# A change to a kernel

A Trainium2 kernel in raw Bass. Each change is traced through the code before it is run; then its result is given, and at the end why.

## The inputs

From the reference program:

~~~python
D_MODEL = 1024
BATCH = 1
SEQ = 512
DEPTH = 2
H_A = 8
D_A = 64
H_I = 4
D_I = 64
TOPK_MAX = 256
H_B = 4
D_B = 64
D_FF = 2816
CONV_W = 3
PLE_DIM = 256
ROPE_THETA = 10000.0
Q_BLOCK = 128
EPS = 1e-6
W_A = H_A * D_A
W_B = H_B * 2 * D_B
N_IN = W_A + D_A + D_A + H_I * D_I + D_I + H_I + 2 * (H_B * 2 * D_B) + W_B + 2 * D_MODEL
DEPTH_2 = 1
CHUNK = 64
N_PREV_CHUNKS = 8
BAND = (N_PREV_CHUNKS + 1) * CHUNK
HEAD_DIM = 64
N_HEADS_ATTN = 8
N_HEADS_RWKV = 8
D_ATTN = N_HEADS_ATTN * HEAD_DIM
D_RWKV = N_HEADS_RWKV * HEAD_DIM
REL_CLIP = 128
DECAY_LORA = 64
AAA_LORA = 64
MV_LORA = 32
GATE_LORA = 160
N_GROUPS = 4
EXPERTS_PER_GROUP = 8
N_EXPERTS = N_GROUPS * EXPERTS_PER_GROUP
TOP_K_IN_GROUP = 2
D_EXPERT = 256
D_PLE = 256
DEEPNORM_ALPHA = (2 * DEPTH_2) ** 0.25
DEEPNORM_BETA = (8 * DEPTH_2) ** -0.25
LN_EPS = 1e-5
GN_EPS = 64e-5
NEG_INF = -1e30
Q0 = 0
K0 = D_ATTN
V0 = 2 * D_ATTN
RW0 = 3 * D_ATTN
RW_COLS = 3 * D_RWKV + DECAY_LORA + AAA_LORA + GATE_LORA
def setup_inputs(seed=0):
    out = dict(first_inputs(seed))
    for name, value in second_inputs(seed + 1).items():
        if name != "x":
            out[name + "_2"] = value
    return out
def setup_inputs(seed=0):
    import zlib
    import numpy as np
    out = dict(_drawn_inputs(seed))
    spreads = {}
    factors = {'g_qa': 5.098,
     'g_ka': 5.593,
     'lam_q1': 2.971,
     'lam_k2': 2.721,
     'g_ple_norm': 3.547,
     'rel_bias_2': 44.139,
     'decay_up_2': 6.228,
     'aaa_base_2': 8.0,
     'k_k_2': 200.0,
     'k_a_2': 8.0,
     'r_k_2': 3.493,
     'gn_g_2': 30.923,
     'gn_b_2': 78.153,
     'router_grp_bias_2': 6.672,
     'router_exp_bias_2': 22.042}
    for name, (base, spread) in spreads.items():
        noise = np.random.default_rng([zlib.crc32(name.encode()), seed]).standard_normal(out[name].shape)
        drawn = base * np.exp(spread * noise) if base else spread * noise
        out[name] = __import__('jax').numpy.asarray(drawn.astype(out[name].dtype))
    for name, factor in factors.items():
        out[name] = (out[name] * factor).astype(out[name].dtype)
    return out
~~~

## The kernel

This version passes the check below. Parts that the changes do not touch are left out, as marked.

~~~python
import math
from contextlib import ExitStack
import numpy as np
import concourse.bass as bass
from concourse import mybir
F32 = mybir.dt.float32
F32R = mybir.dt.float32r
I32 = mybir.dt.int32
ALU = mybir.AluOpType
ACT = mybir.ActivationFunctionType
AX = mybir.AxisListType
E = mybir.EngineType
# ... lines 13 to 73 left out
def small_columns():
# ... lines 75 to 81 left out
    for name, n in (("lnig", 8), ("lnib", 8), ("mu", 15), ("dbase", 4), ("abase", 4), ("kk", 4), ("ka", 4),
# ... lines 83 to 86 left out
class Signal:
    def __init__(self, sem, events, step=1):
        self.sem, self.step, self.order, self.sent = sem, step, list(events), 0
        self.value = {e: step * (i + 1) for i, e in enumerate(self.order)}
    def __call__(self, event):
        return self.sem, self.value[event]
    def inc(self, ins, event):
        assert self.order[self.sent] == event, (event, self.order[self.sent])
        self.sent += 1
        ins.then_inc(self.sem, self.step)
# ... lines 97 to 99 left out
    def inc(self, ins):
        self.n += 1
        ins.then_inc(self.sem, 1)
    def __call__(self):
        return self.sem, self.n
class Banks:
# ... lines 106 to 111 left out
        assert key not in self.at, key
        self.uses[b] += 1
        self.at[key] = (b, self.uses[b])
    def ap(self, key):
        return self.aps[self.at[key][0]]
# ... lines 117 to 121 left out
    def first(self, key):
# ... lines 123 to 125 left out
    def full(self, key):
        b, n = self.at[key]
        return self.full_of[b], n
    def filled(self, ins, key):
        ins.then_inc(self.full_of[self.at[key][0]], 1)
    def empty(self, key):
        b, n = self.at[key]
        return self.free_of[b], n
    def emptied(self, ins, key):
        ins.then_inc(self.free_of[self.at[key][0]], 1)
def program(nc, A, out, sizes, cparts, stop=None):
    sp, n_small = small_columns()
    n_const = A["consts"].shape[1]
    n_blocks = len(sizes)
    with ExitStack() as ctx:
# ... lines 141 to 179 left out
        def K(name, j=None):
            a, b = sp[name]
            return sml[:, a:b] if j is None else sml[:, a + j:a + j + 1]
# ... lines 183 to 205 left out
        bank = Banks(aps, [sem(f"full{i}") for i in range(8)], [sem(f"free{i}") for i in range(8)])
        block_end = {}
        PREP_BANKS = ["lowd", "lowa", "kksum", "kkspread", "bonus", "X00", "X01", "tB", "tK", "tV", "LR0", "LR1", "MK0", "MK1"]
# ... lines 209 to 296 left out
        def plan_attention(m):
            jobs = jobs_of(m)
            n_s, n_p, g = 0, 0, 0
            for s in range(len(jobs) + 6):
# ... lines 301 to 303 left out
                while 8 * g < pieces_by(m, s):
# ... lines 305 to 310 left out
                    else:
                        bank.plan(("gate", 2, g - 3), (g - 3) % 2)
                        block_end[gate_block((g - 3) // 2)] = ("gate", 2, g - 3)
# ... lines 314 to 317 left out
                if values_at(jobs, s) and jobs[values_at(jobs, s)[0]][2] == 0:
                    kind, ti, _ = jobs[values_at(jobs, s)[0]]
# ... lines 320 to 330 left out
        def plan_ffn(li):
# ... lines 332 to 334 left out
            for c, cn in enumerate(FCH):
                for _ in range(cn // 2):
# ... lines 337 to 355 left out
        def rk_block(j):
            return SECOND + (9, 13, 16, 19)[j]
        def gate_block(b):
            return SECOND + (8, 11, 12, 15, 18, 21, 22, 23)[b]
        STEPS = (18, 28, 28, 28, 28)
# ... lines 361 to 368 left out
        def gate_blocks_half(stage, step):
            return [b for b in range(GATE_TILES[stage] // 2, GATE_TILES[stage + 1] // 2)
                    if gate_pieces(stage, step - 1) < 16 * (b - GATE_TILES[stage] // 2) + 8 <= gate_pieces(stage, step)]
# ... lines 372 to 374 left out
        def plan_recurrence():
            ring = 0
            for stage in range(5):
                j = stage
                if j < 4:
                    for i in range(3):
                        bank.plan(("rkv", j, i), 2 + ring % 4)
                        ring += 1
                        block_end[rk_block(j) + i // 2] = ("rkv", j, i)
# ... lines 384 to 386 left out
                for g in range(GATE_TILES[stage], GATE_TILES[stage + 1]):
                    bank.plan(("gate", 2, g), g % 2)
                    block_end[gate_block(g // 2)] = ("gate", 2, g)
# ... lines 390 to 396 left out
        def plan_router():
# ... lines 398 to 404 left out
            for i, name in enumerate(("rank", "count", "basis", "owner", "place")):
# ... lines 406 to 502 left out
        pmul = Signal(sem("pmul"), [(m, k) for m in range(2) for k in range(8)])
        ple_h = Signal(sem("ple_h"), pmul.order)
        bias_in, bias_ok = sem("bias_in"), sem("bias_ok")
        h_out, h_back, y_out = sem("h_out"), sem("h_back"), sem("y_out")
# ... lines 507 to 515 stand in the diff
        y_in = [sem(f"y_in{i}") for i in range(4)]
        xab_hi = Signal(sem("xab_hi"), [("a", i) for i in range(4)] + [("b", i) for i in range(4)])
        xab_lo = Signal(sem("xab_lo"), xab_hi.order)
        moe_c, zeroed = sem("moe_c"), sem("zeroed")
        lg_copy, tok_out = sem("lg_copy"), sem("tok_out")
# ... lines 521 to 586 left out
        WDX, GDX = S_(5), [S_(6), S_(8)]
        omu = tz(152, 15)
        hm = (C("blk")[:, 0:1], C("blk")[:, 64:65])
        LORA, SCAN_MASK, KSQ, S2, E1, E3 = [S_(0), S_(1)], S_(2), S_(3), S_(4), S_(5), S_(6)
# ... lines 591 to 596 left out
        class Place:
            def __init__(self, j):
                ca = cparts["cos"][0]
                flat = hT[:, :, :].rearrange("p k n -> p (k n)")
                if j % 2 == 0:
                    AR, two, three, self.BV, room, self.st = (A_(5632, 1024), A_(6656, 1024), A_(7680, 1536), A_(9216, 512),
                                                              A_(9728, 4096), A_(13824, 256))
                else:
                    AR, two, three, self.BV, room, self.st = (A_(0, 1024), A_(1024, 1024), cst[:, ca:ca + 1536],
# ... lines 606 to 612 left out
                self.rT, self.kT, self.vT, self.lw, self.cc, self.aT, self.kkT, self.tm = cells(room, 8)
                self.YT = self.Bt
                self.S = [self.st[:, 0:128], self.st[:, 128:256]]
                self.PC = tz(168 + 8 * (j % 2), 8)
                self.kcols = tz(184, 8)
                self.gcols = tz(192, 8)
        places = [Place(j) for j in range(4)]
# ... lines 620 to 647 left out
        a_, _ = cparts["cos"]
# ... lines 649 to 654 left out
        class Experts:
            def __init__(self):
# ... lines 657 to 661 left out
                self.number = {p: n for n, p in enumerate(self.parts)}
# ... lines 663 to 689 left out
        def R(a, n, x=None):
            return RO[:, a:a + n] if x is None else RO[:, a:a + n].rearrange("p (x y) -> p x y", x=x)
        lg, lgT = R(0, 144, 4), ar[0:36, 12288:12800]
        xn = A3(8192, 4, 1024)
        cm = A_(MOEC, A["moec"].shape[1])
        before, count_to = cm[:, 0:128], cm[:, 128:192]
# ... lines 696 to 698 left out
        gd, oab, extra, owned = R(152, 16, 4), R(608, 128, 4), R(736, 8), R(744, 1)
        dd = R(220, 4)
# ... lines 701 to 711 left out
        def tensor_engine(pe):
            def opened(key, b=bank):
                if not b.first(key):
# ... lines 715 to 718 left out
            def tile(key, w, c, xs, fresh=None):
                ps = opened(key)
                h, l = w
                for i, (k, hi, lo) in enumerate(xs):
                    if fresh:
                        pe.wait_ge(*fresh(k))
# ... lines 725 to 728 left out
            def two_tiles(keys, w, fresh):
                ps = [opened(key) for key in keys]
                h, l = w
                for k, hi, lo in xs:
                    pe.wait_ge(*fresh(k))
                    for i, key in enumerate(keys):
# ... lines 735 to 804 left out
            def linear(name, n0, n_tiles, fresh=None):
                for i in range(n_tiles):
# ... lines 807 to 809 left out
                    tile((name, i), weights(n0 + i // 2, 256), c, xs, fresh if i == 0 else None)
            def first_projections(li):
# ... lines 812 to 823 left out
                for s in range(21):
# ... lines 825 to 871 left out
                    if t is not None:
                        if is_key(t):
# ... lines 874 to 879 left out
                            a, _ = cparts["hbr"]
# ... lines 881 to 904 left out
            def low_and_gates():
# ... lines 906 to 911 left out
                yield from gates(2, gate_block)
            beside2 = low_and_gates()
            def attention(m):
                todo = jobs[m]
                beside = gates(m, lambda b: PER_LAYER * m + 11 + b) if m < 2 else beside2
                for s in range(len(todo) + 6):
                    pair = products_at(todo, s)
                    if pair:
# ... lines 920 to 930 left out
                        for out, (i, e) in zip(ps, pair):
                            q, k, _ = qk_of(m, i, e)
                            mm = pe.matmul(out[:, 0:wide(ti)], q, k, start=True, stop=True)
                            bank.filled(mm, ("qk", m, i, e))
                    for _ in range(fill(m, s)):
                        next(beside)
# ... lines 937 to 1017 left out
            def embed(m, n0):
                def some(i0, i1):
# ... lines 1020 to 1024 left out
                    _, h, l = p_of(m)
# ... lines 1026 to 1118 left out
        def vector_engine(dve):
            cut = [0]
            def cuts_to(n):
                while cut[0] <= min(n, n_blocks - 1):
                    i = cut[0]
                    k = sizes[i]
                    dve.wait_ge(*w_hi(i))
                    w_lo.inc(dve.tensor_tensor(wl[:, i % 3, 0:k], raw[:, i % 3, 0:k], wh[:, i % 3, 0:k].bitcast(F32),
                                               ALU.subtract), i)
                    cut[0] += 1
# ... lines 1129 to 1292 left out
            def rope(li, t):
                dst = head_at(t)
# ... lines 1295 to 1313 left out
            def attention(m, pick):
                todo = jobs[m]
                for s in range(len(todo) + 6):
                    for n in cuts_at(m, s):
                        cuts_to(n)
                    if s < len(todo):
                        kind, ti, h = todo[s]
                        for e in range(2 if kind == "b" else 1):
                            key = ("qk", m, s, e)
                            n = wide(ti)
                            c, _, _ = unit(m, s, e)
                            dst = P2[s % 2] if e else p1_of(s)
# ... lines 1326 to 1330 left out
                            _, _, mask = qk_of(m, s, e)
# ... lines 1332 to 1371 left out
            def normalize(m, s):
                kind, ti, h = jobs[m][s]
                n = wide(ti)
                for e in range(2 if kind == "b" else 1):
                    _, c_sum, c_rec = unit(m, s, e)
# ... lines 1377 to 1384 left out
                s1, s2 = p1_of(s)[:, 0:n], P2[s % 2][:, 0:n]
# ... lines 1386 to 1522 left out
            dve.tensor_scalar(omu, K("mu"), -1.0, 1.0, ALU.mult, ALU.add).then_inc(mu_ok, 1)
# ... lines 1524 to 1538 left out
            def tail():
                def center(r, ti, src, dst):
# ... lines 1541 to 1548 left out
                    v.inc(dve.scalar_tensor_tensor(out=dst, in0=src, scalar=lcol(r, ti, 2), in1=LN_G[r],
                                                   op0=ALU.add, op1=ALU.mult))
                def finish(r, ti, src, dst):
# ... lines 1552 to 1555 left out
                    v.inc(dve.reciprocal(col, col))
                    dve.wait_ge(*v())
                    normed.inc(dve.scalar_tensor_tensor(out=dst, in0=src, scalar=col, in1=LN_B[r], op0=ALU.mult, op1=ALU.add),
# ... lines 1559 to 1575 left out
                def low(ti):
                    for x_ in range(2):
                        key = ("flip", ti, x_)
                        kk = slice(4 * x_, 4 * x_ + 4)
                        dve.wait_ge(*xh(key))
                        bank.emptied(dve.tensor_tensor(XL[:, kk, tt(ti)], bank.ap(key).rearrange("p (k n) -> p k n", n=128),
                                                       XH[:, kk, tt(ti)].bitcast(F32), ALU.subtract), key)
# ... lines 1583 to 1614 left out
        def scalar_engine(act):
            cut = [0]
            def cuts_to(n):
                while cut[0] <= min(n, n_blocks - 1):
                    i = cut[0]
                    k = sizes[i]
                    act.wait_ge(*w_in[i % 3](i))
                    w_hi.inc(act.activation(wh[:, i % 3, 0:k], raw[:, i % 3, 0:k], ACT.Copy), i)
                    cut[0] += 1
            def square_of(r, k):
# ... lines 1625 to 1629 left out
                square.inc(act.activation(ACC if k == 0 else SQ[k % 2], hT[:, k, :], ACT.Square), (r, k))
# ... lines 1631 to 1648 left out
            def layer_norm(r, bname, j, split=True):
                for k in range(KT):
                    act.wait_ge(*(ctr((r, k)) if k < KT - 1 else bank.empty(("mean", r))))
                    csq.inc(act.activation(csq_at(r, k), hT[:, k, :], ACT.Square), (r, k))
# ... lines 1653 to 1656 left out
                if split:
                    for k in range(KT):
                        act.wait_ge(*u_ready(r, k))
                        xh.inc(act.activation(XH[:, k, :], U[k % 3], ACT.Identity, bias=K(bname, j + k)), (r, k))
            def first_projections(li):
# ... lines 1662 to 1669 left out
                for s in range(21):
# ... lines 1671 to 1675 left out
                    if s < 16:
# ... lines 1677 to 1680 left out
                        if s >= 3:
                            act.wait_ge(*bank.full(("win", li, s)))
                            hsq.inc(act.activation(HQ[s % 3], bank.ap(("win", li, s)), ACT.Square), (li, s))
# ... lines 1684 to 1703 left out
            def attention(m):
                todo = jobs[m]
                for s in range(len(todo) + 6):
                    for n in cuts_at(m, s):
                        cuts_to(n)
                    if s < len(todo):
                        kind, ti, h = todo[s]
                        n = wide(ti)
                        for e in range(2 if kind == "b" else 1):
                            dst = P2[s % 2] if e else p1_of(s)
                            c, c_sum, _ = unit(m, s, e)
                            act.wait_ge(*bank.empty(("qk", m, s, e)))
                            sexp.inc(act.activation(dst[:, 0:n], dst[:, 0:n], ACT.Exp, scale=-1.0, bias=c, accum_out=c_sum),
# ... lines 1717 to 1726 left out
                    if 0 <= s - 3 < len(todo) and todo[s - 3][2] == (3 if todo[s - 3][0] == "b" else 7):
                        kind, ti, _ = todo[s - 3]
# ... lines 1729 to 1731 left out
                        if kind == "b":
# ... lines 1733 to 1735 left out
                            bank.emptied(act.activation(TQ, bank.ap(key), ACT.Square), key)
# ... lines 1737 to 1762 left out
            def ffn(li):
# ... lines 1764 to 1766 left out
                for ci, cn in enumerate(FCH):
                    for j in range(0, cn, 2):
                        for which in range(2):
                            n += 1
                            for i in range(2):
# ... lines 1772 to 1778 left out
                                aff.inc(act.activation((FV if which else FG)[q % 2][i], bank.ap(key), ACT.Identity,
                                                       scale=K(f"cw2{li}", f), bias=K(f"cb{li}", f)), (li, q, which, i))
# ... lines 1781 to 1860 left out
            def tail():
# ... lines 1862 to 1864 left out
                def squares(r, ti):
                    act.wait_ge(*meaned((r, ti)))
                    spreadsq.inc(act.activation(JUNK, y2[r - 8][:, ti, :], ACT.Square, bias=lcol(r, ti, 2),
# ... lines 1868 to 1917 left out
        def sync_engine(sync):
            loaded = [0]
            def load_to(n):
                while loaded[0] <= min(n, n_blocks - 1):
# ... lines 1922 to 1924 left out
                    w_in[i % 3].inc(sync.dma_start(raw[:, i % 3, 0:sizes[i]], A["W"][i, :, 0:sizes[i]]), i)
# ... lines 1926 to 1939 left out
            def p_load(m, ready):
                for k in range(2):
                    sync.wait_ge(*ready)
                    sync.dma_start(S_(15 + k), A["pT"][m, :, k]).then_inc(p_in[k], 16)
# ... lines 1944 to 1948 left out
            for i in range(4):
                sync.dma_start(hT[:, 2 * i:2 * i + 2, :], A["xT"][:, 2 * i:2 * i + 2, :]).then_inc(x_in[i], 16)
            sync.dma_start(sml[:, :], A["small"]).then_inc(s_in, 16)
            sync.dma_start(cst[:, 0:512], A["consts"][:, 0:512]).then_inc(c_first, 16)
            load_to(0)
            sync.dma_start(cst[:, 512:n_const], A["consts"][:, 512:n_const]).then_inc(c_in, 16)
# ... lines 1955 to 1979 left out
        def tensor_recurrence(pe, opened, split, weights, xs, spread_heads, beside):
            def rkv(j):
                for i in range(3):
                    if i % 2 == 0:
                        split(rk_block(j) + i // 2)
                    h, l = weights(rk_block(j) + i // 2, 256 if i < 2 else 128)
                    c = slice(128 * (i % 2), 128 * (i % 2) + 128)
                    key = ("rkv", j, i)
# ... lines 1988 to 2004 left out
            def prep(j):
                p = places[j]
                lora = LORA[j % 2]
                pe.wait_ge(lora_in[j % 2], 16 * (j // 2 + 1))
                pe.wait_ge(*pa("wd"))
                for name, r0 in (("lowd", 0), ("lowa", 64)):
# ... lines 2011 to 2017 stand in the diff
                    mm = pe.matmul(ps[:, 2 * ti:2 * ti + 2], KSQ[:, tt(ti)], blk2, start=True, stop=True)
# ... lines 2019 to 2025 stand in the diff
                yield
                ps = [opened((f"X0{h}", j)) for h in range(2)]
                pe.wait_ge(*pv(("BK", j)))
                for c in range(8):
# ... lines 2030 to 2036 left out
                for name, src, ready in (("tB", p.aT, "aT2"), ("tK", p.kT, "kT3"), ("tV", p.vT, "kT3")):
                    ps = opened((name, j))
                    pe.wait_ge(*pv((ready, j)))
# ... lines 2040 to 2054 left out
                for m in (2, 4, 8, 16, 32):
                    pe.wait_ge(*pv((f"L{m}", j)))
# ... lines 2057 to 2065 left out
            def scan(j):
                p = places[j]
# ... lines 2068 to 2131 left out
                pe.wait_ge(*pa("gd1"))
# ... lines 2133 to 2136 left out
            for stage in range(5):
                fresh = rkv(stage) if stage < 4 else iter(())
                if stage == 0:
                    for _ in fresh:
                        pass
                ahead = prep(stage) if stage < 4 else iter(())
                behind = scan(stage - 1) if stage else iter(())
                for k in range(STEPS[stage]):
                    next(behind, None)
                    if stage == 0 or k >= 6:
                        next(ahead, None)
                    elif stage < 4:
                        for _ in range(4):
                            next(fresh)
                    for _ in range(gate_pieces(stage, k) - gate_pieces(stage, k - 1)):
                        next(beside)
        def scalar_low(act, i):
# ... lines 2154 to 2157 left out
            pa.inc(act.activation([WDX, *GDX][i][0:rows, :], bank.ap(("lo", i))[0:rows, :], ACT.Identity,
                                  scale=tz(164 + i)[0:rows, :]), f"lo{i}")
        def vector_low(dve, i):
            rows = 32 if i == 2 else 128
            dst = [WDX, *GDX][i][0:rows, :]
            dve.wait_ge(*pa(f"lo{i}"))
            bank.emptied(dve.scalar_tensor_tensor(out=dst[:, 1:T], in0=bank.ap(("lo", i))[0:rows, 0:T - 1],
                                                  scalar=K("mu", 12 + i)[0:rows, :], in1=dst[:, 1:T],
                                                  op0=ALU.mult, op1=ALU.add), ("lo", i))
        def scalar_recurrence(act, cuts_to, gate):
            def shifted(dst, key, col, event, rows=128):
                act.wait_ge(*bank.full(key))
                pa.inc(act.activation(dst, bank.ap(key)[0:rows, :], ACT.Identity, scale=tz(152 + col)[0:rows, :]), event)
            act.wait_ge(*bank.full(("acc", 2, "c", 3)))
            act.wait_ge(*bank.empty(("lo", 0)))
            act.activation(WD[64:128, :], WDX[64:128, :], ACT.Copy)
            pa.inc(act.activation(WD[0:64, :], WDX[0:64, :], ACT.Tanh), "wd")
            act.wait_ge(*bank.empty(("lo", 1)))
            pa.inc(act.activation(GD[:, 0, :], GDX[0], ACT.Sigmoid), "gd0")
            act.wait_ge(*bank.empty(("lo", 2)))
# ... lines 2178 to 2199 stand in the diff
                act.wait_ge(*pv(("tm", j)))
# ... lines 2201 to 2206 stand in the diff
                for name, dst in (("tB", p.Bn), ("tK", p.Kn), ("tV", p.Vn)):
                    key = (name, j)
                    act.wait_ge(*bank.full(key))
                    bank.emptied(act.activation(dst, bank.ap(key), ACT.Copy), key)
                yield
                yield
                yield
                for m in (2, 4, 8, 16, 32):
                    key = (f"i{m}a", j)
                    act.wait_ge(*bank.full(key))
                    bank.emptied(act.activation(p.T1, bank.ap(key), ACT.Copy), key)
                    yield
                    yield
            def scan(j):
                p = places[j]
# ... lines 2222 to 2234 left out
                sa.inc(act.activation(GSQ, p.YT, ACT.Square), ("gsq", j))
# ... lines 2236 to 2243 left out
                    xab_hi.inc(act.activation(XA[0][:, i, :], YB[i], ACT.Copy), ("a", i))
                    yield
                for i in range(3):
                    xab_hi.inc(act.activation(XB[0][:, i, :], yr[:, i, :], ACT.Copy), ("b", i))
                    yield
# ... lines 2249 to 2264 stand in the diff
            xab_hi.inc(act.activation(XB[0][:, 3, :], yr[:, 3, :], ACT.Copy), ("b", 3))
        def vector_recurrence(dve, cuts_to):
            for g_ in range(max(0, GATE_TILES[0] - 3), GATE_TILES[0]):
                dve.wait_ge(*gate_w[g_ % 4]((2, g_)))
            v.inc(dve.memset(SCAN_MASK, 1.0))
            dve.wait_ge(*v())
            v.inc(dve.memset(c8(SCAN_MASK)[:, :, 0:1], 0.0))
            def shifted(dst, key, col, event, rows=128):
                dve.wait_ge(*pa(event))
                bank.emptied(dve.scalar_tensor_tensor(out=dst[:, 1:T], in0=bank.ap(key)[0:rows, 0:T - 1],
                                                      scalar=K("mu", col)[0:rows, :], in1=dst[:, 1:T],
                                                      op0=ALU.mult, op1=ALU.add), key)
            def m8(name):
                return bc(C(name).unsqueeze(1), [128, 8, 64])
# ... lines 2279 to 2292 stand in the diff
                pv.inc(dve.tensor_tensor_scan(p.cc, SCAN_MASK, p.lw, 0.0, ALU.mult, ALU.add), ("cc", j))
# ... lines 2294 to 2301 stand in the diff
                pv.inc(dve.scalar_tensor_tensor(out=p.kT, in0=S2, scalar=1.0, in1=p.kT, op0=ALU.add, op1=ALU.mult), ("kT", j))
# ... lines 2303 to 2325 stand in the diff
                pv.inc(dve.tensor_tensor(p.Kt, p.kT, E3, ALU.mult), ("BK", j))
                yield
                dve.wait_ge(*pv(("BK", j)))
                pv.inc(dve.tensor_tensor(c8(E3), c8(E3), bc(p.PC.unsqueeze(2), [128, 8, 64]), ALU.mult), ("e3p", j))
# ... lines 2330 to 2335 stand in the diff
                    dve.wait_ge(*bank.full(key))
                    bank.emptied(dve.tensor_tensor(of_head(p.X, h), bank.ap(key)[:, 0:256].rearrange("p (c n) -> p c n", c=4),
                                                   bc(C("lv1").unsqueeze(1), [128, 4, 64]), ALU.mult), key)
                dve.wait_ge(*bank.empty(key))
                pv.inc(dve.tensor_tensor(c8(p.X), c8(p.X), m8("eye"), ALU.add), ("X", j))
                yield
                def masked(name, dst, h):
                    key = (f"{name}{h}", j)
                    dve.wait_ge(*bank.full(key))
                    bank.emptied(dve.tensor_tensor(of_head(dst, h), bank.ap(key).rearrange("p (c n) -> p c n", c=4), tri,
# ... lines 2346 to 2352 left out
                pv.inc(dve.tensor_tensor(c8(p.XT), p.LT, m8("lt1"), ALU.mult), ("XT1", j))
                dve.wait_ge(*pv(("XT1", j)))
                pv.inc(dve.tensor_tensor(c8(p.XT), c8(p.XT), m8("eye"), ALU.add), ("XT", j))
                pv.inc(dve.tensor_tensor(c8(p.Lm), p.LT, m8("lt2"), ALU.mult), ("L2", j))
                yield
                for m in (2, 4, 8, 16, 32):
                    if m < 32:
                        dve.wait_ge(*bank.full((f"i{m}a", j)))
                        pv.inc(dve.tensor_tensor(c8(p.Lm), p.LT, m8(f"lt{2 * m}"), ALU.mult), (f"L{2 * m}", j))
                    yield
                    for x, dst in (("b", p.X), ("c", p.XT)):
                        if x == "c" or m < 32:
                            key = (f"i{m}{x}", j)
                            dve.wait_ge(*bank.full(key))
                            dve.wait_ge(*pv(("XT", j)))
                            if m > 2:
                                dve.wait_ge(*bank.empty((f"i{m // 2}c", j)))
                            bank.emptied(dve.tensor_tensor(dst, dst, bank.ap(key), ALU.add), key)
                    yield
            def scan(j):
                p = places[j]
                for c in range(8):
# ... lines 2375 to 2381 left out
                    for h in range(2):
# ... lines 2383 to 2385 left out
                        if c:
                            ins = dve.scalar_tensor_tensor(out=S1[d], in0=S0[d], scalar=p.PC[hr:hr + 64, c:c + 1], in1=ps,
# ... lines 2388 to 2401 left out
                sv.inc(dve.reciprocal(p.gcols, p.gcols), ("grec", j))
# ... lines 2403 to 2405 left out
                bank.emptied(dve.scalar_tensor_tensor(out=p.YT, in0=p.YT, scalar=K("gng", j), in1=bank.ap(key),
                                                      op0=ALU.mult, op1=ALU.mult), key)
                dve.wait_ge(*bank.empty(key))
                sv.inc(dve.scalar_tensor_tensor(out=p.YT, in0=p.YT, scalar=K("gnb", j), in1=p.BV, op0=ALU.add, op1=ALU.add),
# ... lines 2410 to 2416 left out
            def low(dst, src, event):
                dve.wait_ge(*xab_hi(event))
                i = event[1]
                xab_lo.inc(dve.tensor_tensor(dst[1][:, i, :], src, dst[0][:, i, :].bitcast(F32), ALU.subtract), event)
            def ahead_of_branches():
                for i in range(4):
                    low(XA, YB[i], ("a", i))
                    yield
                for i in range(3):
                    low(XB, yr[:, i, :], ("b", i))
                    yield
# ... lines 2428 to 2443 stand in the diff
                sync.wait_ge(*hn((6, k)))
            sync.dma_start(ar[:, BI:BI + 4096], A["bias"]).then_inc(bias_in, 16)
            sync.dma_start(hsave, hT[:, :, :]).then_inc(h_out, 16)
            for g_ in range(GATE_TILES[0]):
                load_to(gate_block(g_ // 2) + 2 + g_ % 2)
# ... lines 2449 to 2452 left out
            for j in range(2):
                sync.dma_start(LORA[j][:, 0:384], A["lora"][j]).then_inc(lora_in[j], 16)
            for stage in range(5):
                if stage < 4:
                    load_to(rk_block(stage) + 1)
                for g_ in range(GATE_TILES[stage], GATE_TILES[stage + 1]):
                    load_to(gate_block(g_ // 2) + 2 + g_ % 2)
# ... lines 2460 to 2464 left out
                if stage in (1, 2):
                    sync.wait_ge(*bank.full(("gout", stage - 1)))
                    sync.dma_start(LORA[stage - 1][:, 0:384], A["lora"][stage + 1]).then_inc(lora_in[stage - 1], 16)
# ... lines 2468 to 2487 left out
        def tensor_router(pe, opened, embed_some):
            wrt = K("wrt").rearrange("p (k n) -> p k n", n=36)
# ... lines 2490 to 2545 left out
        def vector_router(dve):
# ... lines 2547 to 2555 left out
            gm, gs = R(144, 4), R(148, 4)
            oh, eq = R(168, 16, 4), R(184, 16, 4)
            mx, m1, m2, w1, w2 = R(200, 4), R(204, 4), R(208, 4), R(212, 4), R(216, 4)
            me, oa, ob, qq = R(224, 128, 4), R(352, 128, 4), R(480, 128, 4), oab
            key = ("route", 1)
            dve.wait_ge(*bank.full(key))
            bank.emptied(dve.tensor_tensor(lg, bank.ap(key)[:, 0:144].rearrange("p (x y) -> p x y", x=4),
                                           bc(K("rbias").unsqueeze(1), [128, 4, 36]), ALU.add), key)
# ... lines 2564 to 2574 left out
            def first_of(dst, src, m, last):
# ... lines 2576 to 2579 left out
                last(dve.tensor_tensor(dst, qq, w4(mx, 32), ALU.is_equal))
# ... lines 2581 to 2587 left out
            vv(dve.reciprocal(gs, gs))
            dve.wait_ge(dexp, 1)
            vv(dve.tensor_scalar(w1, dd, 1.0, None, ALU.add))
            vv(dve.reciprocal(w1, w1))
# ... lines 2592 to 2595 left out
            rank, basis, prod = R(224, 128, 4), R(752, 64), R(816, 128, 4)
            place, tile_, over_ = R(944, 8), R(952, 8), R(960, 8)
            some = R(968, 8)
# ... lines 2599 to 2654 left out
        def tensor_experts(pe, opened, tiles):
            b = moe.bank(tiles[0])
            first, last = tiles[0], tiles[-1]
# ... lines 2658 to 2663 left out
            def hidden(i):
# ... lines 2665 to 2667 left out
                for q in range(4):
# ... lines 2669 to 2672 left out
                    for kk in range(2):
                        k = 2 * q + kk
                        if k < 7:
                            pe.matmul(ps, xs_[:, k, :], h[:, kk, :], start=k == 0, stop=False)
                        mm = pe.matmul(ps[0:SLOT, :], xs_[:, k, 0:SLOT], l[:, kk, :], start=False, stop=False)
# ... lines 2678 to 2696 left out
            tokens(first)
            for i in tiles:
# ... lines 2699 to 2701 left out
                if i > first:
# ... lines 2703 to 2705 left out
        def scalar_experts(act, tiles):
            b = moe.bank(tiles[0])
            first, last = tiles[0], tiles[-1]
            cut = [4 * first]
            def cuts_to(u):
                while cut[0] <= min(u, 4 * last + 3):
                    i, part_ = cut[0] // 4, cut[0] // 2 % 2
                    act.wait_ge(*moe.landed(i, part_))
                    if i >= first + 2:
                        act.wait_ge(*moe.used(i - 2, part_))
                    moe.hi.inc(act.activation(moe.high(cut[0]), moe.unit(cut[0], 0), ACT.Copy), cut[0])
                    cut[0] += 1
# ... lines 2718 to 2721 left out
            def down(i):
                key = ("dn", i, 1)
                act.wait_ge(*b.full(key))
                if i >= first + 2:
                    act.wait_ge(*moe.y_out[i % 2](i - 2))
                b.emptied(act.activation(YE[i % 2][:, 512:1024], b.ap(key)[0:SLOT, :], ACT.Copy), key)
            cuts_to(4 * first + 1)
            tokens(first)
            cuts_to(4 * first + 3)
            for i in tiles:
# ... lines 2732 to 2740 left out
                if i > first:
# ... lines 2742 to 2746 left out
        def vector_experts(dve, tiles):
            b = moe.bank(tiles[0])
            first, last = tiles[0], tiles[-1]
            cut = [4 * first]
            def cuts_to(u):
                while cut[0] <= min(u, 4 * last + 3):
                    dve.wait_ge(*moe.hi(cut[0]))
                    moe.lo.inc(dve.tensor_tensor(moe.unit(cut[0], 1), moe.unit(cut[0], 0), moe.high(cut[0]).bitcast(F32),
                                                 ALU.subtract), cut[0])
                    cut[0] += 1
# ... lines 2757 to 2761 left out
            def down(i):
                key = ("dn", i, 0)
                dve.wait_ge(*b.full(key))
                if i >= first + 2:
                    dve.wait_ge(*moe.y_out[i % 2](i - 2))
                b.emptied(dve.tensor_copy(YE[i % 2][:, 0:512], b.ap(key)[0:SLOT, :]), key)
            cuts_to(4 * first + 1)
            tokens(first)
            cuts_to(4 * first + 3)
            for i in tiles:
# ... lines 2772 to 2780 left out
                if i > first:
# ... lines 2782 to 2790 left out
        def pool_experts(pool, tiles):
            b = moe.bank(tiles[0])
            first, last = tiles[0], tiles[-1]
# ... lines 2794 to 2806 left out
            for i in range(first, first + 3):
                gather(i)
            gather(first + 3)
            for i in tiles:
                if i < last:
                    gather(i + 4)
                if i > first:
# ... lines 2814 to 2822 left out
        def sync_router(sync, load_to):
            static = expert_weights_in(sync, range(NE), lambda i, part_: A["WE"][i, part_])
            sync.wait_ge(*bank.full(("branch", 2, 7, 1)))
            sync.dma_start(cm, A["moec"]).then_inc(moe_c, 16)
            for _ in range(5):
                next(static)
# ... lines 2829 to 2833 left out
            for _ in range(RING - 5):
                next(static)
            sync.wait_ge(*routed("owner"))
            return static
        def tail_in(sync, n_tiles):
            sync.wait_ge(*moe.bank(n_tiles - 1).full(("tok", n_tiles - 1)))
            sync.dma_start(flat(scr[:, 0:4, :]), A["W"][LAST_W]).then_inc(w_last, 16)
# ... lines 2841 to 2845 left out
        def sync_experts(sync, static):
            for _ in static:
                pass
            sync.wait_ge(*routed("slots"))
            sync.dma_start(A_(12288, 2048), A["rows"][0]).then_inc(rows_in[0], 16)
# ... lines 2851 to 2853 left out
        def sync_more_experts(sync):
            def expert(i, part_):
                e = nc.values_load(owner[0:1, i - NE:i - NE + 1], engines=[E.SP], min_val=0, max_val=NE - 1)
                return A["WE"][bass.ds(e, 1), part_, :, :].rearrange("o p n -> p (o n)")
            sync.wait_ge(h_again, 16)
            sync.sem_inc(ended, 1)
            for _ in expert_weights_in(sync, range(NE, NT), expert):
                pass
# ... lines 2862 to 2864 left out
        def sync_tail(sync):
# ... lines 2866 to 2870 left out
            sync.dma_start(flat(hT[:, 0:4, :]), A["rows"][1]).then_inc(rows_in[1], 16)
# ... lines 2872 to 2906 left out
def weight_blocks(W):
# ... lines 2908 to 2947 left out
    rkv = [[cols(w, np.concatenate([s, 512 + s])), cols(w, 1024 + s)]
# ... lines 2949 to 2977 left out
def lay_out(inp):
# ... lines 2979 to 2987 left out
    for i in range(2):
# ... lines 2989 to 2992 left out
        a, _ = parts[f"lam{i}"]
# ... lines 2994 to 3002 left out
    a, _ = parts["mu"]
# ... lines 3004 to 3058 left out
~~~

## The check

Each version is built for the chip and then run in the instruction-level simulator with its race detector on. The run must end, and the outputs must be finite and agree with the reference within bounds. A version can fail by a data race, a semaphore race, a deadlock, NaN or inf, wrong values, a read of memory that it has not written, or a refusal by the build. The simulator fills memory that was never written with NaN and refuses most reads of bytes that still belong to an earlier tile.

## Change 1, to the kernel above

~~~diff
--- before.py
+++ after.py
@@ -507,9 +507,9 @@
         lora_in = [sem("lora_in0"), sem("lora_in1")]
         mu_ok = sem("mu_ok")
         pa = Signal(sem("pa"), ["lo0", "lo1", "lo2", "wd", "gd0", "gd1"] +
-                    [(x, j) for j in range(4) for x in ("r", "k", "v", "ksq", "kroot", "e1", "e2", "e3")])
+                    [(x, j) for j in range(4) for x in ("r", "k", "ksq", "v", "kroot", "e1", "e2", "e3")])
         pv = Signal(sem("pv"), [(x, j) for j in range(4) for x in
-                                ("kkT", "lw", "cc", "tm", "t2", "kT", "s2", "krec", "aT", "PC", "R", "A", "BK", "e3p", "aT2",
+                                ("kkT", "lw", "cc", "tm", "krec", "t2", "kT", "s2", "aT", "PC", "R", "A", "BK", "e3p", "aT2",
                                  "kT3", "X", "XT1", "XT", "L2", "L4", "L8", "L16", "L32")])
         sa = Signal(sem("sa"), [(x, j) for j in range(4) for x in ("gsq", "groot")])
         sv = Signal(sem("sv"), [(x, j) for j in range(4) for x in ("grec", "yt1")])
@@ -2011,7 +2011,6 @@
                     ps = opened((name, j))
                     mm = pe.matmul(ps, lora[r0:r0 + 64, 0:128], WD[r0:r0 + 64, :], start=True, stop=True)
                     bank.filled(mm, (name, j))
-                yield
                 ps = opened(("kksum", j))
                 pe.wait_ge(*pa(("ksq", j)))
                 for ti in range(4):
@@ -2019,7 +2018,9 @@
                 bank.filled(mm, ("kksum", j))
                 yield
                 spread_heads(("kkspread", j), p.kcols.rearrange("p (t h) -> p t h", t=4), pv(("krec", j)))
+                yield
                 ps = opened(("bonus", j))
+                pe.wait_ge(*pv(("s2", j)))
                 mm = pe.matmul(ps, C("blk"), S2, start=True, stop=True)
                 bank.filled(mm, ("bonus", j))
                 yield
@@ -2178,22 +2179,30 @@
             pa.inc(act.activation(GD[0:32, 1, :], GDX[1][0:32, :], ACT.Sigmoid), "gd1")
             for g_ in range(max(0, GATE_TILES[0] - 3), GATE_TILES[0]):
                 act.wait_ge(*gate_w[g_ % 4]((2, g_)))
-            def prep(j):
+            def fresh(j):
                 p = places[j]
                 if j >= 2:
                     act.wait_ge(*bank.empty(("gout", j - 2)))
                 if j == 1:
                     act.wait_ge(h_out, 16)
                     act.wait_ge(y_out, 16)
-                for i, (dst, x) in enumerate(((p.rT, "r"), (p.kT, "k"), (p.vT, "v"))):
-                    shifted(dst, ("rkv", j, i), 4 * i + j, (x, j))
+                yield
+                yield
+                shifted(p.rT, ("rkv", j, 0), j, ("r", j))
+                yield
+                yield
+                shifted(p.kT, ("rkv", j, 1), 4 + j, ("k", j))
+                yield
+                act.wait_ge(*pv(("kkT", j)))
+                pa.inc(act.activation(KSQ, p.kkT, ACT.Square), ("ksq", j))
+                yield
+            def prep(j):
+                p = places[j]
+                shifted(p.vT, ("rkv", j, 2), 8 + j, ("v", j))
                 for name, dst, base in (("lowd", p.lw, "dbase"), ("lowa", p.aT, "abase")):
                     key = (name, j)
                     act.wait_ge(*bank.full(key))
                     bank.emptied(act.activation(dst, bank.ap(key), ACT.Sigmoid, bias=K(base, j)), key)
-                yield
-                act.wait_ge(*pv(("kkT", j)))
-                pa.inc(act.activation(KSQ, p.kkT, ACT.Square), ("ksq", j))
                 yield
                 act.wait_ge(*bank.empty(("kksum", j)))
                 pa.inc(act.activation(p.kcols, p.kcols, ACT.Sqrt), ("kroot", j))
@@ -2201,6 +2210,7 @@
                 pa.inc(act.activation(E1, p.cc, ACT.Exp), ("e1", j))
                 pa.inc(act.activation(p.tm, p.tm, ACT.Exp), ("e2", j))
                 pa.inc(act.activation(E3, p.cc, ACT.Exp, scale=-1.0), ("e3", j))
+                yield
                 yield
                 yield
                 yield
@@ -2249,16 +2259,20 @@
             for stage in range(5):
                 ahead = prep(stage) if stage < 4 else ahead_of_branches()
                 behind = scan(stage - 1) if stage else iter(())
+                first = fresh(stage) if stage < 4 else iter(())
                 if stage == 0:
                     cuts_to(rk_block(0) + 2)
+                    for _ in first:
+                        pass
                 for k in range(STEPS[stage]):
+                    next(behind, None)
+                    next(first, None)
+                    if stage in (0, 4) or k >= 6:
+                        next(ahead, None)
                     if 0 < stage < 4 and k in (2, 7):
                         cuts_to(rk_block(stage) + k // 4 + 2)
                     for b in gate_blocks_half(stage, k):
                         cuts_to(gate_block(b) + 2)
-                    next(behind, None)
-                    if stage in (0, 4) or k >= 6:
-                        next(ahead, None)
                     for g_ in gates_done(stage, k):
                         gate(2, g_)
             act.wait_ge(*bank.empty(("gout", 3)))
@@ -2279,14 +2293,23 @@
             tri = bc(C("tri").unsqueeze(1), [128, 4, 128])
             def of_head(ap, h):
                 return ap.rearrange("p (c h n) -> p c h n", c=4, h=2)[:, :, h, :]
+            def fresh(j):
+                p = places[j]
+                yield
+                yield
+                shifted(p.rT, ("rkv", j, 0), j, ("r", j))
+                v.inc(dve.memset(p.st, 0.0))
+                yield
+                yield
+                shifted(p.kT, ("rkv", j, 1), 4 + j, ("k", j))
+                dve.wait_ge(*bank.empty(("rkv", j, 1)))
+                pv.inc(dve.tensor_scalar(p.kkT, p.kT, K("kk", j), None, ALU.mult), ("kkT", j))
+                yield
             def prep(j):
                 p = places[j]
-                for i, (dst, x) in enumerate(((p.rT, "r"), (p.kT, "k"), (p.vT, "v"))):
-                    shifted(dst, ("rkv", j, i), 4 * i + j, (x, j))
-                v.inc(dve.memset(p.st, 0.0))
-                dve.wait_ge(*bank.empty(("rkv", j, 1)))
-                pv.inc(dve.tensor_scalar(p.kkT, p.kT, K("kk", j), None, ALU.mult), ("kkT", j))
-                yield
+                shifted(p.vT, ("rkv", j, 2), 8 + j, ("v", j))
+                dve.wait_ge(*bank.full(("kksum", j)))
+                bank.emptied(dve.tensor_scalar(p.kcols, bank.ap(("kksum", j))[:, 0:8], 1e-24, None, ALU.max), ("kksum", j))
                 dve.wait_ge(*bank.empty(("lowd", j)))
                 pv.inc(dve.tensor_scalar(p.lw, p.lw, -math.exp(-0.5), None, ALU.mult), ("lw", j))
                 dve.wait_ge(*pv(("lw", j)))
@@ -2294,8 +2317,8 @@
                 dve.wait_ge(*pv(("cc", j)))
                 pv.inc(dve.tensor_tensor(p.tm, p.cc, p.lw, ALU.subtract), ("tm", j))
                 yield
-                dve.wait_ge(*bank.full(("kksum", j)))
-                bank.emptied(dve.tensor_scalar(p.kcols, bank.ap(("kksum", j))[:, 0:8], 1e-24, None, ALU.max), ("kksum", j))
+                dve.wait_ge(*pa(("kroot", j)))
+                pv.inc(dve.reciprocal(p.kcols, p.kcols), ("krec", j))
                 dve.wait_ge(*bank.empty(("lowa", j)))
                 pv.inc(dve.tensor_scalar(S2, p.aT, -1.0, K("ka", j), ALU.add, ALU.mult), ("t2", j))
                 dve.wait_ge(*pv(("t2", j)))
@@ -2303,23 +2326,19 @@
                 dve.wait_ge(*pv(("kT", j)))
                 pv.inc(dve.scalar_tensor_tensor(out=S2, in0=p.rT, scalar=K("rk", j), in1=p.kT, op0=ALU.mult, op1=ALU.mult),
                        ("s2", j))
-                dve.wait_ge(*pa(("kroot", j)))
-                pv.inc(dve.reciprocal(p.kcols, p.kcols), ("krec", j))
                 yield
                 key = ("kkspread", j)
                 dve.wait_ge(*bank.full(key))
                 bank.emptied(dve.tensor_tensor(p.kkT, p.kkT, bank.ap(key), ALU.mult), key)
                 dve.wait_ge(*bank.empty(key))
                 pv.inc(dve.tensor_tensor(p.aT, p.aT, p.kkT, ALU.mult), ("aT", j))
+                yield
                 dve.wait_ge(*pa(("e1", j)))
                 pv.inc(dve.tensor_copy(p.PC, c8(E1)[:, :, 63]), ("PC", j))
                 pv.inc(dve.tensor_tensor(p.AR4[:, :, 1, :], c8(p.rT), c8(E1), ALU.mult), ("R", j))
                 dve.wait_ge(*pa(("e2", j)))
                 pv.inc(dve.scalar_tensor_tensor(out=p.AR4[:, :, 0, :], in0=c8(p.kkT), scalar=-1.0, in1=c8(p.tm),
                                                 op0=ALU.mult, op1=ALU.mult), ("A", j))
-                key = ("bonus", j)
-                dve.wait_ge(*bank.full(key))
-                bank.emptied(dve.tensor_tensor(p.BV, bank.ap(key), p.vT, ALU.mult), key)
                 dve.wait_ge(*pa(("e3", j)))
                 dve.wait_ge(*pv(("A", j)))
                 dve.tensor_tensor(p.Bt, p.aT, E3, ALU.mult)
@@ -2330,6 +2349,9 @@
                 dve.wait_ge(*pv(("e3p", j)))
                 pv.inc(dve.tensor_tensor(p.aT, p.aT, E3, ALU.mult), ("aT2", j))
                 pv.inc(dve.tensor_tensor(p.kT, p.kT, E3, ALU.mult), ("kT3", j))
+                key = ("bonus", j)
+                dve.wait_ge(*bank.full(key))
+                bank.emptied(dve.tensor_tensor(p.BV, bank.ap(key), p.vT, ALU.mult), key)
                 yield
                 for h in range(2):
                     key = (f"X0{h}", j)
@@ -2428,16 +2450,22 @@
             for stage in range(5):
                 ahead = prep(stage) if stage < 4 else ahead_of_branches()
                 behind = scan(stage - 1) if stage else iter(())
+                first = fresh(stage) if stage < 4 else iter(())
                 if stage == 0:
                     cuts_to(rk_block(0) + 2)
+                    for _ in first:
+                        pass
                 for k in range(STEPS[stage]):
-                    if 0 < stage < 4 and k in (2, 7):
-                        cuts_to(rk_block(stage) + k // 4 + 2)
-                    for b in gate_blocks_half(stage, k):
-                        cuts_to(gate_block(b) + 2)
                     next(behind, None)
+                    next(first, None)
                     if stage in (0, 4) or k >= 6:
                         next(ahead, None)
+                    if 0 < stage < 4 and k in (3, 8):
+                        cuts_to(rk_block(stage) + (k - 1) // 4 + 2)
+                    for b in gate_blocks_half(stage, k - 1):
+                        cuts_to(gate_block(b) + 2)
+                for b in gate_blocks_half(stage, STEPS[stage] - 1):
+                    cuts_to(gate_block(b) + 2)
             low(XB, yr[:, 3, :], ("b", 3))
         def sync_second(sync, load_to, gate_out, gates_in, gates_back, dump, p_load):
             for k in range(8):
~~~

### Trace

1. The hunks in order.
- H1: `pa` order becomes r, k, ksq, v, kroot; `pv` moves `krec` ahead of `t2`.
- H2: tensor `prep` drops the yield after `lowa`, adds one after `kkspread`, adds `pe.wait_ge(*pv(("s2", j)))`.
- H3: scalar `fresh(j)` takes the entry waits, r, k, ksq; `prep` keeps v, the sigmoids, kroot, exps, and gains a yield.
- H4: scalar loop adds `next(first)` and moves `cuts_to` behind the generators.
- H5: vector `fresh(j)` takes r, `memset(p.st)`, k, kkT; the `kksum` read, `krec` and the `bonus` read move.
- H6: vector loop adds `next(first)`; cuts move to k in (3, 8), gate cuts one step later plus a last flush.

2. Do the `Signal.inc` asserts hold? Scalar emits r (k=2), k (k=4), ksq (k=5), then from k=6 v, kroot, e1, e2, e3: the new `pa` list. Vector emits kkT (k=4), lw, cc, tm, then krec, t2, kT, s2, then aT, then PC, R, A, BK: the new `pv` list. The scalar `fresh` has six yields and its last work comes in call six, k=5, ahead of `prep` at k=6. Both asserts are satisfied.

3. Generator lengths. Scalar `prep` loses one yield and gains one. Vector `prep` loses the yield after kkT and gains the one after aT. Tensor does likewise. With `STEPS` 18 at stage 0 and 22 calls later, the same number of calls finishes each generator.

4. New step alignment, s = k−6 (s = k at stage 0).
- s0: tensor lowd, lowa, kksum; scalar v, two sigmoids; vector v, kksum max, lw, cc, tm.
- s1: tensor kkspread (needs krec); scalar kroot, exps; vector krec, t2, kT, s2.
- s2: tensor bonus (needs s2); vector kkspread read, aT.
- s3: tensor X0 (needs BK); vector PC to kT3, bonus read.
Within s0: kksum needs ksq (k=5), which needs kkT (k=4). Vector v needs `pa` v, which needs rkv 2 full. kroot needs kksum emptied at s0. No cycle among these waits.

5. Bank reuse: `opened` waits for the previous user of a bank to be emptied. The `bonus` bank is now emptied at the end of vector s3, after BK. Tensor s3 opens `X00`, `X01` before waiting on BK. The rkv ring is `2 + ring % 4`. The bank assignment of `PREP_BANKS` is left out. If `X00` or `X01` shared the bank of `bonus`, tensor would wait on the vector bonus read; that read needs bonus full (tensor s2) and scalar exps (s1), besides the waits ahead of it in vector's queue, and precedes the vector X0 wait, so it likely still proceeds. If `kkspread` or `kksum` follows rkv 2 on a bank, v is emptied first in vector s0. With a four-bank ring lowd or lowa needs r, k or v emptied by vector; the scalar shifts that those emptyings wait for all come before the scalar sigmoid's wait in scalar order. None of these stalls.

6. Weight cuts. Tensor runs `next(fresh)` four times for k=0..5, 24 calls over three projections, 8 each: r in k=0,1, k in k=2,3, v in k=4,5. `split(rk_block+1)` falls at k=4. Scalar shifts r at k=2 and k at k=4, each after tensor's steps. The vector cut of `rk_block+2` falls at the end of k=3, the scalar one at the end of k=2; since `cuts_to` is cumulative, `rk_block+1` is cut by then, before tensor k=4. Vector k=2,3 work waits only on tensor k≤3. Gate cuts: `gate_blocks_half(stage, k)` fires at the middle of block b and cuts b+2, a block needed about 24 pieces later, so a one-step delay leaves room. At k=0, `gate_blocks_half(stage, -1)` compares `gate_pieces(-2) < 8 <= gate_pieces(-1)`; the body of `gate_pieces` is left out. The flush covers step `STEPS-1`.

7. Does a cut overwrite `wh` slot i%3 while tensor reads block i−3? The scalar cut waits `w_in`, and the sync loads guarded through `block_end` are unchanged. Cuts only move later, so that chain keeps its order.

8. `p.kcols = tz(184, 8)` is one buffer for all j. The vector max writes it at s0 of stage j. Last readers in j−1: the `spread_heads` matmuls, followed by the vector wait on `bank.full(kkspread)`, and krec, covered by the same chain (tensor waited krec). Ordered. The reciprocal waits `pa(kroot)`, and Sqrt waits kksum empty.

9. `KSQ` write at scalar k=5 against the kksum matmuls of j−1: scalar waited `bank.empty(("kksum", j-1))`, which follows full. Ordered.

10. `S2`. Vector t2 at s1 writes `S2`; the previous reader is the bonus matmul of j−1, and vector waited `bank.full(bonus)` in j−1. The bonus matmul formerly relied on krec following s2; it now has its own `pv(("s2", j))` wait, which closes the gap the reordering opened.

11. `E1`, `E3`, `p.tm` writes by scalar at s1 wait `pv(tm, j)`, a count above PC, R, kT3 of j−1 on the same semaphore. The bonus read after kT3 touches `p.BV`, `p.vT`, not the E buffers.

12. Same-engine read after write on vector. The Trainium skill, "VectorE: DVE Perf Modes", states that the drain does not make such a read safe, so each needs a wait.
- `p.rT`, written by shifted r, is read at s2 event: the wait on `bank.empty(rkv 1)` and the later waits on `pv` kT are for vector's own later instructions in its in-order queue.
- `p.vT`, shifted at s0, read at the bonus multiply after waits on lw … e3p, all later vector increments.
- kT is rewritten at s1 after kkT read it; `wait pv(lw)` exceeds kkT's count.
- `p.aT` at `Bt`: `wait pv(A)` exceeds aT.
- kkT read by A: written at kkspread, `bank.empty(key)` waited.

13. Earlier writes into places. Scalar writes `p.rT` at k=2 while `scan(j-1)` uses the other place. The entry waits `gout j-2`, `h_out`, `y_out` moved to k=0, ahead of the first write. Can they stall at k=0? gout j−2 was emptied in the previous stage. `h_out` follows a DMA issued before the gate loads; the `y_out` DMA line is left out, and scan(0) step 0 precedes it in scalar order. Vector `memset(p.st)` follows `wait pa(r)`, hence those waits. Its reader is scan(j), many vector waits later. `p.BV` is read in `scan` by vector after later `pv` waits such as XT1. Tensor's tV reads `p.vT` after kT3, later than shifted v.

14. Stage 0: `first` is drained after `cuts_to(rk_block(0)+2)`; tensor drains rkv(0) into banks 2, 3, 4 without needing any emptied by this stage. `lo` reads precede. At stage 4 `first` is empty.

15. Weighing. The asserts, counts and cross-engine orders close on printed lines. The riskiest new access is the bonus matmul's read of `S2`, closed by `pe.wait_ge(*pv(("s2", j)))`; next is the earlier write of `p.rT`, closed by the moved `gout`, `h_out`, `y_out` waits. The remaining risk is a stall through the unseen bank plan or the `y_out` timing. The forecast is a pass.

Verdict before the run: it passes the check (chance of passing: 70 in 100).

### Result

The version passed the check. It also gave the right result on a Trainium2 chip.

## Why change 1 passed

A near version deadlocked:

~~~text
DeadlockException: Deadlock detected!
simulate(): machine quiescent with 52 timeline(s) still parked — deadlock:
  core 0 I-10405: parked on SemWait { wait: SyncWait { sync_type: semaphore, id: 190, ant_name: Some("pv"), wait_mode: sem_ge_imm, wait_value: Some(37), wait_reg: None }, receive_overhead_ns: 29 }
  core 0 I-16884: parked on SemWait { wait: SyncWait { sync_type: semaphore, id: 119, ant_name: Some("w_hi"), wait_mode: sem_ge_imm, wait_value: Some(150), wait_reg: None }, receive_overhead_ns: 7 }
[cut]
~~~

From that version to this one:

~~~diff
--- before.py
+++ after.py
@@ -2462,5 +2462,5 @@
                         next(ahead, None)
                     if 0 < stage < 4 and k in (3, 8):
-                        cuts_to(rk_block(stage) + k // 4 + 2)
+                        cuts_to(rk_block(stage) + (k - 1) // 4 + 2)
                     for b in gate_blocks_half(stage, k - 1):
                         cuts_to(gate_block(b) + 2)
~~~

The tightest place was the vector cut, which the change moved from `k in (2, 7)` to `k in (3, 8)`. Each vector `cuts_to(n)` waits on `w_hi(i)` up to block n, so vector must not ask for a block that scalar has not cut by then if scalar's cut of it lies behind a wait on something vector sends only later.

Scalar asks for `rk_block + 2//4 + 2` = +2 at k=2 and `7//4 + 2` = +3 at k=7. With `(k - 1) // 4` vector asks for +2 at k=3 and +3 at k=8, the same blocks.

The near version kept `k // 4`: k=3 still gives +2, but k=8 gives +4. At stage 1 that is `SECOND + 17`, while scalar's k=7 cut reaches `SECOND + 16`. Vector parks on `w_hi`, as I-16884 does.

I-10405 waits for `pv` 37. The list has 24 events for each j, and `BK` is the 13th, so 37 is `("BK", 1)`. That is likely tensor's `pe.wait_ge(*pv(("BK", j)))` at k=10, two yields after the `bonus` matmul. Vector sends BK only at k=9, after its k=8 cut. Scalar at k=11, four yields after `e3`, waits for `tB` full, which tensor fills after that wait. Scalar's later gate cut is likely what would have passed block +4; `gate_pieces` is not printed.

The rule comes from the code. The passing version also ran correctly on a chip.

The trace in hindsight. Step 6 touched the deciding line but computed only k=3; it skipped k=8, where `(8 - 1) // 4 + 2` = +3 equals scalar's target at k=7. The place the near version broke went untested.

Step 6's b+2 is `gate_block(b) + 2`, two on in block number and not always gate b+2; for b=0 it is `SECOND + 10`, the second block of `rk_block(0)`. The margin in step 6 was a guess on the unseen `gate_pieces`.

Steps 4 and 5 misplace s3: two yields follow the `bonus` matmul, so tensor opens `X00`, `X01` and waits on BK at s4, and a yield follows BK on vector, so e3p to kT3 and the `bonus` read fall at s4 too. Step 3 counts calls, not the yields left out. Steps 5, 7 and 13 rest on left-out lines. The run settles the stalls feared through the bank plan and `y_out`.

To carry over. When a step number at which one engine calls a cumulative helper is shifted and the target is computed from that step number, compute the target at every listed step. Compare it with what the producing engine has sent by then, and check whether the producer's next send lies behind a wait on the consumer.
